# A change to a kernel

A Trainium2 kernel in raw Bass. Each change is traced through the code before it is run; then its result is given, and at the end why.

## The inputs

From the reference program:

~~~python
D_MODEL = 1024
BATCH = 1
SEQ = 512
DEPTH = 2
N_A_LAYERS = DEPTH // 2
N_B_LAYERS = DEPTH - N_A_LAYERS
CONV_WIDTH = 3
N_HEADS = 16
HEAD_DIM = D_MODEL // N_HEADS
N_KV_HEADS = 4
GQA_GROUP = N_HEADS // N_KV_HEADS
CMP_BLOCK = 32
CMP_STRIDE = 16
CMP_HIDDEN = 4 * HEAD_DIM
SEL_BLOCK = 64
SEL_TOP = 16
WINDOW = 512
Q_BLOCK = 128
N_EXPERTS = 16
N_GROUPS = 4
EXPERTS_PER_GROUP = N_EXPERTS // N_GROUPS
TOP_K = 2
D_FF_EXPERT = D_MODEL // 2
ALPHA = (2 * DEPTH) ** 0.25
BETA = (8 * DEPTH) ** -0.25
LN_EPS = 1e-5
NEG = -1e30
FORCE = 1e9
kernel_name = "hybrid_shortconv_nsa_yoco_moe"
_drawn_inputs = setup_inputs
def setup_inputs(seed: int = 0) -> dict:
    key = jax.random.key(seed)
    ks = jax.random.split(key, 24)
    f32 = jnp.float32
    D = D_MODEL
    nrm = lambda k, shape, s: jax.random.normal(k, shape, f32) * s
    gate_pattern = jnp.repeat(jnp.array([0.0, 0.0, 1.0, 0.0, 0.0, 1.0], f32), D)
    return {
        "x": nrm(ks[0], (BATCH, SEQ, D), 1.0),
        "c": nrm(ks[1], (BATCH, D), 1.0),
        "ada_w": nrm(ks[2], (DEPTH, D, 6 * D), 0.1 * D ** -0.5),
        "ada_b": gate_pattern[None, :] + nrm(ks[3], (DEPTH, 6 * D), 0.02),
        "ln_g": 1.0 + nrm(ks[4], (DEPTH, 2, D), 0.02),
        "ln_b": nrm(ks[5], (DEPTH, 2, D), 0.02),
        "conv_w_in": nrm(ks[6], (N_A_LAYERS, D, 3 * D), D ** -0.5),
        "conv_w": nrm(ks[7], (N_A_LAYERS, CONV_WIDTH, D), CONV_WIDTH ** -0.5),
        "conv_b": nrm(ks[8], (N_A_LAYERS, D), 0.02),
        "conv_w_out": nrm(ks[9], (N_A_LAYERS, D, D), BETA * D ** -0.5),
        "w_kv": nrm(ks[10], (D, 6 * N_KV_HEADS * HEAD_DIM), D ** -0.5),
        "cmp_pe": nrm(ks[11], (2, CMP_BLOCK, HEAD_DIM), 0.02),
        "cmp_w1": nrm(ks[12], (2, CMP_BLOCK * HEAD_DIM, CMP_HIDDEN), (CMP_BLOCK * HEAD_DIM) ** -0.5),
        "cmp_b1": nrm(ks[13], (2, CMP_HIDDEN), 0.02),
        "cmp_w2": nrm(ks[14], (2, CMP_HIDDEN, HEAD_DIM), CMP_HIDDEN ** -0.5),
        "cmp_b2": nrm(ks[15], (2, HEAD_DIM), 0.02),
        "w_qg": nrm(ks[16], (N_B_LAYERS, D, N_HEADS * HEAD_DIM + 3 * N_HEADS), D ** -0.5),
        "b_g": nrm(ks[17], (N_B_LAYERS, 3 * N_HEADS), 0.02),
        "w_o": nrm(ks[18], (N_B_LAYERS, N_HEADS * HEAD_DIM, D), BETA * (N_HEADS * HEAD_DIM) ** -0.5),
        "router_w": nrm(ks[19], (D, N_EXPERTS), D ** -0.5),
        "router_bias": nrm(ks[20], (N_EXPERTS,), 0.01),
        "w_gu": nrm(ks[21], (DEPTH, N_EXPERTS, D, 2 * D_FF_EXPERT), D ** -0.5),
        "w_down": nrm(ks[22], (DEPTH, N_EXPERTS, D_FF_EXPERT, D), BETA * D_FF_EXPERT ** -0.5),
    }
def setup_inputs(seed=0):
    import zlib
    import numpy as np
    out = dict(_drawn_inputs(seed))
    spreads = {}
    factors = {'cmp_pe': 13.681, 'cmp_b1': 5.288, 'cmp_b2': 4.704, 'b_g': 26.675}
    for name, (base, spread) in spreads.items():
        noise = np.random.default_rng([zlib.crc32(name.encode()), seed]).standard_normal(out[name].shape)
        drawn = base * np.exp(spread * noise) if base else spread * noise
        out[name] = __import__('jax').numpy.asarray(drawn.astype(out[name].dtype))
    for name, factor in factors.items():
        out[name] = (out[name] * factor).astype(out[name].dtype)
    return out
~~~

## The kernel

This version passes the check below. Parts that the changes do not touch are left out, as marked.

~~~python
from contextlib import ExitStack
import concourse.bass as bass
from concourse import mybir
F32 = mybir.dt.float32
F32R = mybir.dt.float32r
BF16 = mybir.dt.bfloat16
U32 = mybir.dt.uint32
ALU = mybir.AluOpType
ACT = mybir.ActivationFunctionType
AX_X = mybir.AxisListType.X
P = 128
BANK = 512
D = 1024
SEQ = 512
DEPTH = 2
KD = D // P
TT = SEQ // P
NH, HD, NKV = 16, 64, 4
GQA = NH // NKV
NCMP, CMP_STRIDE, CMP_BLOCK = 31, 16, 32
NE, NG, EPG, FF = 16, 4, 4, 512
# ... lines 22 to 24 left out
BLK = 2048
NRAW = 6
NSPLIT = 3
# ... lines 28 to 33 left out
def hybrid_trunk(nc, x, c, ada_w, ada_b, ln_g, ln_b, conv_w_in, conv_w, conv_b, conv_w_out,
# ... lines 35 to 49 left out
    B_KV = B_MOE[0] + NE * EBLK
    B_KVG = [B_KV, B_KV + 2, B_KV + 6]
# ... lines 52 to 58 left out
    with ExitStack() as ctx:
# ... lines 60 to 64 left out
        def at(name, shape, dt, offset):
            return nc.alloc_sbuf_tensor_at(name, shape, dt, offset=offset)
# ... lines 67 to 80 left out
            def at(self, value):
                return self.sem, self.base + value
        w_lo_at = place[0]
        raw = new("raw", [P, NRAW, BLK], F32)
        w_lo = at("w_lo", [P, NRAW, BLK], F32R, w_lo_at)
        w_hi_at = place[0]
        w_hi = new("w_hi", [P, NSPLIT, BLK], F32R)
        KB = 1024
# ... lines 89 to 94 left out
        ident = new("ident", [P, P], F32)
# ... lines 96 to 109 left out
        mod_cols = new("mod_cols", [P, 6, KD], F32)
# ... lines 111 to 113 left out
        xt = at("xt", [P, TT, D], F32, X0)
        z = at("z", [P, 4, SEQ + 2], F32, X0)
        ct = at("ct", [P, 4, SEQ], F32, X0 + 4 * (SEQ + 2) * 4)
        u_hi = at("u_hi", [P, KD, SEQ], F32R, U0)
        u_lo = at("u_lo", [P, KD, SEQ], F32R, U0 + 16 * KB)
        u_t = at("u_t", [P, KD, SEQ], F32, U0 + 16 * KB)
# ... lines 120 to 135 left out
        bank = [ctx.enter_context(nc.psum_tensor(f"bank{i}", [P, BANK], F32)) for i in range(8)]
        raw_in = [sem(f"raw_in{i}") for i in range(NRAW)]
        hi_done, lo_done, blk_used = sem("hi_done"), sem("lo_done"), sem("blk_used")
# ... lines 139 to 149 left out
        x_full = sem("x_full")
# ... lines 151 to 166 left out
        def row_free(eng, *keys):
            for key in keys:
                eng.sem_inc(row_used[row_slot(key)], 1)
# ... lines 170 to 183 left out
        def mm3(o, lh, ll, rh, rl, start, stop):
            nc.tensor.matmul(o, lh, rl, start=start, stop=False)
            nc.tensor.matmul(o, ll, rh, start=False, stop=False)
            return nc.tensor.matmul(o, lh, rh, start=False, stop=stop)
# ... lines 188 to 244 left out
        def pro_load(sp, n):
            h, v, part = n // 4, (SC1, SH1)[n // 2 % 2], n % 2
# ... lines 247 to 251 left out
        def pro_macs(dve, n):
            h, v, part = n // 4, n // 2 % 2, n % 2
            a = acc[:, v, h * BANK:(h + 1) * BANK]
            dve.wait_ge(*pro_in[n % 4].at(16 * (n // 4 + 1)))
            for kk in range(4):
# ... lines 257 to 259 left out
                else:
                    dve.wait_ge(*pro_mac.at(4 * n + kk))
# ... lines 262 to 292 left out
        def pro_copy_act(act):
            for k in range(4, KD):
                act.wait_ge(*pro_turned.at(k + 1))
                nc.scalar.activation(u_t[:, k, :], bank[4 + k % 4][:], ACT.Copy).then_inc(pro_act.sem, 1)
        def pro_parts_act(act, h):
            for k in range(4 * h, 4 * h + 4):
# ... lines 299 to 306 left out
                nc.scalar.activation(u_t[:, k, :], src, ACT.Copy, scale=acol[:, k:k + 1]).then_inc(pro_act.sem, 1)
# ... lines 308 to 321 left out
        def ada_loads(pool, s, j):
# ... lines 323 to 330 left out
            pool.dma_start((s.accs[0:1, n % s.n_acc, :] if s.bias is None else s.bias[0:1, :]), ada_b[l:l + 1, v * D:(v + 1) * D]).then_inc(s.bias_in.sem, 16)
# ... lines 332 to 377 left out
        def mod_sums(pe, s, j, banks):
# ... lines 379 to 382 left out
            for h in range(2):
                m = nc.tensor.matmul(banks[h][0:1, :], ones_col[:, 0:1],
                                     s.accs[:, n % s.n_acc, h * BANK:(h + 1) * BANK], start=True, stop=True)
            m.then_inc(s.summed.sem, 1)
        def mod_rows(act, s, j, banks):
# ... lines 388 to 391 left out
            dst = s.row[0:1, n % s.n_acc, :] if s.bias is None else s.row[0:1, :]
            for h in range(2):
                nc.scalar.activation(dst[:, h * BANK:(h + 1) * BANK], banks[h][0:1, :],
                                     ACT.Copy).then_inc(s.row_made.sem, 1)
        class Turn:
            def __init__(self, ready=None, banks=(4, 5, 6, 7), split=True):
                self.banks = banks
                self.ready = ready or Count("turn_ready", TT)
                self.turned = Count("turn_turned", 2 * TT)
                self.hi, self.lo = Count("turn_hi", 2 * TT), Count("turn_lo", 2 * TT * split)
        def turn_pe(pe, s, src, i):
            pe.wait_ge(*s.ready.at(i + 1))
            for h in range(2):
                n = 2 * i + h
                if n >= 4:
                    pe.wait_ge(*s.lo.at(n - 3))
                for q in range(4):
                    t = nc.tensor.transpose(bank[s.banks[n % 4]][:, q * P:(q + 1) * P],
                                            src[:, (4 * h + q) * P:(4 * h + q + 1) * P], ident[:])
                t.then_inc(s.turned.sem, 1)
        def turn_act(act, s, dst_hi, i):
            for h in range(2):
                n = 2 * i + h
                act.wait_ge(*s.turned.at(n + 1))
                nc.scalar.activation(dst_hi[:, 4 * h:4 * h + 4, i * P:(i + 1) * P],
                                     bank[s.banks[n % 4]][:].rearrange("p (k t) -> p k t", k=4),
                                     ACT.Copy).then_inc(s.hi.sem, 1)
        def turn_pe_plain(pe, s, src, i):
            pe.wait_ge(*s.ready.at(i + 1))
            for h in range(2):
                n = 2 * i + h
                if n >= 4:
                    pe.wait_ge(*s.hi.at(n - 3))
                for q in range(4):
# ... lines 426 to 459 stand in the diff
                n = 2 * i + h
                dve.wait_ge(*s.hi.at(n + 1))
                part = (slice(None), slice(4 * h, 4 * h + 4), slice(i * P, (i + 1) * P))
                nc.vector.tensor_tensor(dst_lo[part], bank[s.banks[n % 4]][:].rearrange("p (k t) -> p k t", k=4),
                                        dst_hi[part].bitcast(F32), ALU.subtract).then_inc(s.lo.sem, 1)
        def modulate(dve, s, l, sc, sh, i):
            if i == 0:
                wait_row(dve, ("mod", l, sc))
                wait_row(dve, ("mod", l, sh))
            if i >= 2:
                dve.wait_ge(*s.turned.at(2 * (i - 1)))
            u = us[:, i % 2, :]
            m = nc.vector.scalar_tensor_tensor(out=u, in0=row(("mod", l, sc)), scalar=1.0, in1=xt[:, i, :],
                                               op0=ALU.add, op1=ALU.mult)
            link(dve, dve_n, dve_step, m)
            m = nc.vector.tensor_tensor(u, u, row(("mod", l, sh)), ALU.add).then_inc(s.ready.sem, 1)
            if i == TT - 1:
                dve.wait_ge(*s.ready.at(TT))
                row_free(dve, ("mod", l, sc), ("mod", l, sh))
        class Norm:
            def __init__(self, l, w):
                self.l, self.w, self.gate = l, w, ("mod", l, (G1, G2)[w])
                (self.stat, self.root, self.coef, self.norm, self.gain, self.done) = (
                    Count("ln_" + n, TT) for n in ("stat", "root", "coef", "norm", "gain", "done"))
        def norm_stats(dve, s, i):
            for h in range(2):
                b = nc.vector.bn_stats(ln_stat[:, i, 6 * h:6 * h + 6], xt[:, i, h * BANK:(h + 1) * BANK])
                b.then_inc(dve_step, 1)
                dve_n[0] += 1
            dve.wait_ge(dve_step, dve_n[0])
            nc.vector.bn_aggr(ln_mv[:, i, 0:2], ln_stat[:, i, :].rearrange("p (a b) -> p a b", b=6)
                              ).then_inc(s.stat.sem, 1)
        def norm_root(act, s, i):
            act.wait_ge(*s.stat.at(i + 1))
            nc.scalar.activation(ln_mv[:, i, 2:3], ln_mv[:, i, 1:2], ACT.Sqrt, bias=eps_col[:, 0:1]
                                 ).then_inc(s.root.sem, 1)
        def norm_coef(dve, s, i):
            dve.wait_ge(*s.root.at(i + 1))
            link(dve, dve_n, dve_step, nc.vector.reciprocal(ln_mv[:, i, 3:4], ln_mv[:, i, 2:3]))
            nc.vector.tensor_scalar(ln_mv[:, i, 4:5], ln_mv[:, i, 0:1], ln_mv[:, i, 3:4], -1.0, ALU.mult,
                                    ALU.mult).then_inc(s.coef.sem, 1)
        def norm_apply(act, s, i):
            act.wait_ge(*s.coef.at(i + 1))
            nc.scalar.activation(xt[:, i, :], xt[:, i, :], ACT.Identity, bias=ln_mv[:, i, 4:5],
                                 scale=ln_mv[:, i, 3:4]).then_inc(s.norm.sem, 1)
        def norm_rows_pool(pool, s, turn):
            wait_row(pool, ("g", s.l, s.w))
            wait_row(pool, ("b", s.l, s.w))
            pool.wait_ge(*turn.lo.at(2 * TT))
            for i in range(TT):
                nc.gpsimd.tensor_tensor(xt[:, i, :], xt[:, i, :], row(("g", s.l, s.w)), ALU.mult).then_inc(s.gain.sem, 1)
                pool.wait_ge(*s.gain.at(i + 1))
                nc.gpsimd.tensor_tensor(xt[:, i, :], xt[:, i, :], row(("b", s.l, s.w)), ALU.add).then_inc(s.done.sem, 1)
# ... lines 513 to 517 left out
        def norm_last_dve(dve, s, i):
            if i == 0:
                wait_row(dve, ("g", s.l, s.w))
                wait_row(dve, ("b", s.l, s.w))
            dve.wait_ge(*s.stat.at(i + 1))
            nc.vector.scalar_tensor_tensor(out=xt[:, i, :], in0=xt[:, i, :], scalar=ln_mv[:, i, 0:1],
                                           in1=row(("g", s.l, s.w)), op0=ALU.subtract, op1=ALU.mult).then_inc(s.gain.sem, 1)
            dve.wait_ge(*s.root.at(i + 1))
            nc.vector.reciprocal(ln_mv[:, i, 3:4], ln_mv[:, i, 2:3]).then_inc(s.coef.sem, 1)
            dve.wait_ge(*s.gain.at(i + 1))
            dve.wait_ge(*s.coef.at(i + 1))
            nc.vector.scalar_tensor_tensor(out=xt[:, i, :], in0=xt[:, i, :], scalar=ln_mv[:, i, 3:4],
                                           in1=row(("b", s.l, s.w)), op0=ALU.mult, op1=ALU.add).then_inc(s.done.sem, 1)
        norms = {(l, w): Norm(l, w) for l in range(DEPTH) for w in range(2)}
        turn_u, turn_moe0, turn_x, turn_q, turn_moe1 = (
# ... lines 533 to 538 left out
        def proj_pe(pe, s, b0, free, between):
            for n in range(2):
                for kh in range(2):
                    b = b0 + 2 * n + kh
                    pe.wait_ge(lo_done, b + 1)
                    if kh == 0:
                        free(n)
                    wh = w_hi[:, b % NSPLIT, :].rearrange("p (k n) -> p k n", k=4)
                    wl = w_lo[:, b % NRAW, :].rearrange("p (k n) -> p k n", k=4)
                    if n == 1 and kh == 0:
                        cols_pe(pe, moes[0])
                    for i in range(TT):
                        if n == 0 and kh == 1 and i == 0:
                            pe.wait_ge(conv_lo, 2 * 4)
                        if n == 1 and kh == 0 and i == TT - 1:
                            pe.wait_ge(*moes[0].pre.at(1))
# ... lines 555 to 559 left out
                        if kh == 1 and i < TT - 1:
                            m.then_inc(s.mm.sem, 1)
                        if n == 0 and kh == 1 and i == 1:
                            between()
                    m.then_inc(blk_used, 1)
        def proj_residual(dve, s, ln, n, i):
            if n == 0 and i == 0:
                wait_row(dve, ln.gate)
            if i < TT - 1:
                dve.wait_ge(*s.mm.at((TT - 1) * n + i + 1))
            else:
                dve.wait_ge(blk_used, s.b0 + 2 * n + 2)
# ... lines 572 to 578 left out
        conv_c, conv_z, conv_t, conv_v, conv_hi, conv_lo = (sem("conv_" + n) for n in ("c", "z", "t", "v", "hi", "lo"))
# ... lines 580 to 585 left out
        def conv_product(eng, g, m):
            if m < 3:
                eng.wait_ge(conv_mm, 3 * g + m + 1)
            else:
                eng.wait_ge(blk_used, conv_order.index((g, 1)) + 1)
        def conv_pe(pe):
            for b in range(N_CIN):
# ... lines 593 to 597 left out
                pe.wait_ge(lo_done, b + 1)
                wh = w_hi[:, b % NSPLIT, :].rearrange("p (k n) -> p k n", k=4)
                wl = w_lo[:, b % NRAW, :].rearrange("p (k n) -> p k n", k=4)
                for m in range(4):
# ... lines 602 to 608 left out
                    for kk in range(4):
# ... lines 610 to 612 left out
                        c_ = slice(m * P, (m + 1) * P)
                        mm = mm3(conv_bank(g, m)[:], wh[:, kk, c_], wl[:, kk, c_], u_hi[:, k, :], u_lo[:, k, :],
                                 start=(k == 0), stop=(k == KD - 1))
                    if kh == 1 and m < 3:
                        mm.then_inc(conv_mm, 1)
# ... lines 618 to 622 left out
                mm.then_inc(blk_used, 1)
# ... lines 624 to 631 left out
        def conv_act(act):
            for b in range(N_CIN):
                g, kh = conv_order[b]
                half, part = g // 3, g % 3
# ... lines 636 to 638 left out
                if kh == 1:
                    if part == 0:
                        for m in range(4):
# ... lines 642 to 646 left out
                            nc.scalar.activation(ct[:, m, :], conv_bank(g, m)[:], ACT.Copy).then_inc(conv_c, 1)
                    if part == 1:
                        for m in range(4):
                            q = 4 * half + m
                            act.wait_ge(conv_z, q + 1)
                            nc.scalar.activation(ct[:, m, :], z[:, m, 2:2 + SEQ], ACT.Identity,
                                                 bias=small[:, C_CB + q:C_CB + q + 1],
                                                 scale=small[:, C_CW + 16 + q:C_CW + 17 + q]).then_inc(conv_t, 1)
                    if part == 2:
                        for m in range(4):
                            q = 4 * half + m
                            act.wait_ge(conv_v, q + 1)
                            nc.scalar.activation(v_hi[:, q, :], ct[:, m, :], ACT.Copy).then_inc(conv_hi, 1)
# ... lines 660 to 669 left out
        def conv_dve(dve):
            for b in range(N_CIN):
                g, kh = conv_order[b]
                half, part = g // 3, g % 3
# ... lines 674 to 716 left out
        def front_dve(dve, s, proj, b0, times):
            l, ln = s.l, s.ln0
# ... lines 719 to 791 left out
        PAIRS = NE // 2
# ... lines 793 to 861 left out
        moes = [Moe(l) for l in range(DEPTH)]
# ... lines 863 to 1043 left out
        def step_hi(act, s, pair, p, i):
            b, slot, used, hslot = step_block(s, pair, p, i)
            if not isinstance(b, int) or b < B_END:
                act.wait_ge(raw_in[slot], 16 * used + 16)
                act.wait_ge(blk_used, b - NSPLIT + 1)
                nc.scalar.activation(w_hi[:, hslot, :], raw[:, slot, :], ACT.Copy).then_inc(hi_done, 1)
        def step_lo(dve, s, pair, p, i):
            b, slot, _, hslot = step_block(s, pair, p, i)
            if not isinstance(b, int) or b < B_END:
                dve.wait_ge(hi_done, b + 1)
                nc.vector.tensor_tensor(w_lo[:, slot, :], raw[:, slot, :], w_hi[:, hslot, :].bitcast(F32),
                                        ALU.subtract).then_inc(lo_done, 1)
        def gate_up(pe, s, pair, p, i, q, j):
            b, slot, _, hslot = step_block(s, pair, p, i)
            pe.wait_ge(lo_done, b + 1)
            for kk in range(2):
                k = 2 * j + kk
                for h in range(2):
                    c_ = slice(kk * D + h * FF, kk * D + (h + 1) * FF)
# ... lines 1063 to 1065 left out
        def expert_pe(pe, s, pair, p, last=False):
# ... lines 1067 to 1090 left out
            for j in range(2):
                b, slot, _, hslot = step_block(s, pair, p, j + (2 if last else 4))
                pe.wait_ge(lo_done, b + 1)
                for kk in range(2):
                    k = 2 * j + kk
                    for h in range(2):
                        c_ = slice(kk * D + h * BANK, kk * D + (h + 1) * BANK)
# ... lines 1098 to 1100 left out
        def expert_act(act, s, pair, p, last=False):
# ... lines 1102 to 1122 left out
            act.wait_ge(blk_used, s.b0 + EBLK * (e + 1) + (0 if last else 2))
# ... lines 1124 to 1130 left out
        def expert_dve(dve, s, pair, p, last=False):
# ... lines 1132 to 1136 left out
            else:
                dve.wait_ge(blk_used, s.b0 + EBLK * (NE - 1))
# ... lines 1139 to 1181 left out
        class Over:
            def __init__(self, l):
                (self.weights_in, self.gate_up, self.silu, self.h, self.turned, self.ht, self.down,
                 self.added, self.step) = (
                    sem(f"over{l}_" + n) for n in ("weights_in", "gate_up", "silu", "h", "turned", "ht",
# ... lines 1187 to 1195 left out
        def over_sp(sp, s):
            o = overs[s.l]
            with if_over(sp, s):
                sp.wait_ge(blk_used, s.b0 + EBLK * NE)
# ... lines 1200 to 1205 left out
        def over_pe(pe, s):
            o = overs[s.l]
            with if_over(pe, s):
                pe.wait_ge(*s.y_made.at(NE))
                with pe.Fori(0, NE) as e:
                    pe.wait_ge(o.weights_in, 32 * e + 32)
                    for i in range(TT):
# ... lines 1213 to 1223 left out
                        m.then_inc(o.turned, 1)
# ... lines 1225 to 1232 left out
        def over_act(act, s):
            o = overs[s.l]
            with if_over(act, s):
                with act.Fori(0, NE) as e:
                    for i in range(TT):
                        act.wait_ge(o.gate_up, TT * e + i + 1)
                        nc.scalar.activation(over_sg[:], bank[0][:], ACT.Silu).then_inc(o.silu, 1)
                        act.wait_ge(o.turned, TT * e + i + 1)
# ... lines 1241 to 1243 left out
        def over_dve(dve, s):
# ... lines 1245 to 1248 left out
            with if_over(dve, s):
                dve.wait_ge(blk_used, s.b0 + EBLK * NE)
# ... lines 1251 to 1270 left out
                wait_row(dve, s.ln.gate)
# ... lines 1272 to 1276 left out
        def moe_sp(sp, s, next_blocks):
# ... lines 1278 to 1288 left out
            with sp.Fori(1, PAIRS - 1) as pair:
                step_load(sp, s, pair, 0)
                step_load(sp, s, pair, 1)
            step_load(sp, s, PAIRS - 1, 0)
            step_load(sp, s, PAIRS - 1, 1, last=True)
# ... lines 1294 to 1296 left out
        def moe_pool(pool, s):
            for p in range(2):
                pool.wait_ge(*s.u_out[p].at(32))
            for e in range(NE):
                gather(pool, s, e // 2, e % 2)
                if e == 2:
                    row_load(pool, ("mod", s.l, G2))
                    pool.wait_ge(*s.ln0.done.at(TT))
                    row_free(pool, ("g", s.l, 0), ("b", s.l, 0))
                    row_load(pool, ("g", s.l, 1))
                    row_load(pool, ("b", s.l, 1))
            for p in range(2):
                pool.wait_ge(*s.y_out[p].at(16 * (PAIRS - p)))
# ... lines 1310 to 1314 left out
                                            in_offset=bass.IndirectOffsetOnAxis(ap=yrow[:, k, i:i + 1], axis=0)
                                            ).then_inc(s.yg_in[i].sem, 16)
            if s.l == 0:
                norm_rows_pool(pool, s.ln, turn_x)
        def moe_act(act, s):
            act.wait_ge(*s.exp_in.at(1))
            nc.scalar.activation(aff[:], aff[:], ACT.Exp).then_inc(s.expd.sem, 1)
            rows_act(act, s, 0, 0)
            begin_act(act, s)
# ... lines 1324 to 1335 stand in the diff
            dve.wait_ge(*s.listed.at(1))
            one_hot(dve, s, 0, 0)
            one_hot(dve, s, 0, 1)
            list_dve(dve, s, 0, 0)
            list_dve(dve, s, 0, 1)
            x_rows_dve(dve, s, 0)
            x_rows_dve(dve, s, 1)
            rows_dve(dve, s, 0, 0)
            x_rows_dve(dve, s, 2)
            x_rows_dve(dve, s, 3)
            places_dve(dve, s)
            begin_dve(dve, s)
            all_experts(dve, expert_dve, s)
# ... lines 1349 to 1370 stand in the diff
            y = us[:, i % 2, :]
            for h in range(2):
                c_ = slice(h * BANK, (h + 1) * BANK)
                m = nc.vector.tensor_tensor(y[:, c_], bank[2 * (i % 2) + h][:], row(s.ln.gate)[:, c_], ALU.mult)
            m.then_inc(s.gated.sem, 1)
            dve.wait_ge(*s.gated.at(i + 1))
            nc.vector.scalar_tensor_tensor(out=xt[:, i, :], in0=xt[:, i, :], scalar=ALPHA, in1=y, op0=ALU.mult,
                                           op1=ALU.add).then_inc(s.res.sem, 1)
            dve.wait_ge(*s.res.at(i + 1))
        def combine_pe(pe, s, i):
# ... lines 1381 to 1383 left out
            if i >= 2:
                pe.wait_ge(*s.gated.at(i - 1))
            for h in range(2):
                c_ = slice(h * BANK, (h + 1) * BANK)
                o = bank[2 * (i % 2) + h][:]
                nc.tensor.matmul(o, dg[:, 2 * i, :], yg[2 * i][:, c_], start=True, stop=False)
                nc.tensor.matmul(o, dg[:, 2 * i + 1, :], yg[2 * i + 1][:, c_], start=False, stop=False)
            if i == 0:
                pe.wait_ge(*s.y_made.at(NE))
            for h in range(2):
                c_ = slice(h * BANK, (h + 1) * BANK)
                m = nc.tensor.matmul(bank[2 * (i % 2) + h][:], woh_t[:, i, :], ye[:, 1, c_], start=False, stop=True)
            m.then_inc(s.comb.sem, 1)
        def moe_pe(pe, s, proj):
            front_pe(pe, s, proj)
            places_pe(pe, s)
            list_pe(pe, s, 0, 0)
            list_pe(pe, s, 0, 1)
            pe.wait_ge(*s.turn.hi.at(2 * TT))
            pe.wait_ge(*s.tok_made.at(2))
            rows_pe(pe, s, 0, 0)
            begin_pe(pe, s)
            all_experts(pe, expert_pe, s)
# ... lines 1407 to 1416 stand in the diff
        VW = HD
        vsw = at("vsw", [P, 2, TT, NKV, VW], F32, S0)
        S1 = S0 + (2 * TT * NKV * VW * 4 + 31) // 32 * 32
        kct = at("kct", [P, 4, SEQ], F32, S1)
        fl = at("fl", [P, 16, NC4], F32, S1 + 8 * KB)
        fl_lo = at("fl_lo", [P, 16, NC4], F32R, S1 + 8 * KB)
        fl_hi = at("fl_hi", [P, 16, NC4], F32R, S1 + 16 * KB)
        q2 = at("q2", [P, 2, GQA, SEQ], F32R, S1)
        vo0 = at("vo0", [P, 2, SEQ], F32R, S1 + 16 * KB)
        prob = at("prob", [P, 3, SEQ], F32, S1 + 20 * KB)
        prob_t = at("prob_t", [P, 3, SEQ], F32, S1 + 26 * KB)
        k2 = at("k2", [P, NKV, 4, SEQ], F32R, V0)
        vo = at("vo", [P, NKV, 4, SEQ], F32R, V0)
# ... lines 1430 to 1434 left out
        gate_t = at("gate_t", [P, SEQ], F32, S1 + 14 * KB)
# ... lines 1436 to 1459 left out
        prob_ct = at("prob_ct", [P, SEQ], F32, A0 + 10 * KB)
        vb2 = at("vb2", [P, HD], F32, S1 + 3 * KB + 512)
        kv_mm, kv_copy, kv_khi, kv_klo, kv_v = (sem("kv_" + n) for n in ("mm", "copy", "khi", "klo", "v"))
        fl_made, fl_hi_made, fl_lo_made = sem("fl_made"), sem("fl_hi"), sem("fl_lo")
        att_in, att_const = sem("att_in"), sem("att_const")
        gelu_made, kc_mm, kcf_made, kc_hi_made, kc_made = (sem(n) for n in ("gelu_made", "kc_mm", "kcf_made",
                                                                            "kc_hi_made", "kc_made"))
        wg_in, wg_hi_made, wg_lo_made, gate_mm, gate_sum, gate_sig, gate_made = (
            sem(n) for n in ("wg_in", "wg_hi_made", "wg_lo_made", "gate_mm", "gate_sum", "gate_sig", "gate_made"))
# ... lines 1469 to 1499 stand in the diff
                pe.wait_ge(kv_v, 4)
            for kh in range(2):
                b = B_KVG[g] + kh
# ... lines 1503 to 1534 stand in the diff
                if m < 3:
                    act.wait_ge(kv_mm, m + 1)
                else:
                    act.wait_ge(blk_used, B_KVG[0] + 2)
                nc.scalar.activation(kct[:, m, :], bank[m][:], ACT.Copy).then_inc(kv_copy, 1)
        def k_hi_act(act, g):
            for m in range(2):
                act.wait_ge(kv_mm, 3 + 5 * (g - 1) + m + 1)
                src = bank[kbanks[g][m]]
                for h in range(2):
                    part = slice(h * HD, (h + 1) * HD)
                    for o in range(2):
                        a = nc.scalar.activation(k2[o * HD:(o + 1) * HD, 2 * m + h, g - 1, :],
                                                 src[part, :], ACT.Copy)
                    a.then_inc(kv_khi, 1)
        def k_lo_dve(dve, g):
            for m in range(2):
                src = bank[kbanks[g][m]]
                for h in range(2):
                    dve.wait_ge(kv_khi, 4 * (g - 1) + 2 * m + h + 1)
                    part = slice(h * HD, (h + 1) * HD)
                    for o in range(2):
                        a = nc.vector.tensor_tensor(k2[o * HD:(o + 1) * HD, 2 * m + h, 2 + g - 1, :],
                                                    src[part, :], k2[part, 2 * m + h, g - 1, :].bitcast(F32),
                                                    ALU.subtract)
                    a.then_inc(kv_klo, 1)
        def v_dve(dve, g):
            for i in range(TT):
                if i < TT - 1:
                    dve.wait_ge(kv_mm, 3 + 5 * (g - 1) + 2 + i + 1)
                else:
                    dve.wait_ge(blk_used, B_KVG[g] + 2)
                nc.vector.tensor_copy(vsw[:, g - 1, i, :, :],
                                      bank[vbanks[g][i]][:, 0:2 * P].rearrange("p (h d) -> p h d", d=HD)
                                      ).then_inc(kv_v, 1)
        def flat_dve(dve, i):
            dve.wait_ge(kv_copy, 2 * i + 2)
            if i:
                dve.wait_ge(fl_hi_made, 1)
                dve.wait_ge(blk_used, B_CMP[0] + 2)
# ... lines 1575 to 1586 left out
        def flat_act(act, i):
            act.wait_ge(fl_made, i + 1)
            if i:
                act.wait_ge(blk_used, B_CMP[0] + 2)
            nc.scalar.activation(fl_hi[:], fl[:], ACT.Copy).then_inc(fl_hi_made, 1)
# ... lines 1592 to 1596 left out
        def compress_pe(pe, i, kh):
            if kh == 0:
                pe.wait_ge(fl_lo_made, i + 1)
                if i == 0:
                    pe.wait_ge(kv_copy, 4)
# ... lines 1602 to 1604 left out
            pe.wait_ge(lo_done, b + 1)
            wh = w_hi[:, b % NSPLIT, :].rearrange("p (k n) -> p k n", n=HC * P)
            wl = w_lo[:, b % NRAW, :].rearrange("p (k n) -> p k n", n=HC * P)
            for kk in range(8):
                k = 8 * kh + kk
                for hc in range(HC):
                    c_ = slice(hc * P, (hc + 1) * P)
                    mm = mm3(cmp_bank(i, hc)[:, 0:NC4], wh[:, kk, c_], wl[:, kk, c_], fl_hi[:, k, :],
                             fl_lo[:, k, :], start=(k == 0), stop=(k == 15))
            mm.then_inc(blk_used, 1)
        def compress_out_pe(pe, i):
            if i == 0:
                pe.wait_ge(att_in, 16 * 3)
                pe.wait_ge(*turn_q.lo.at(2 * TT))
            pe.wait_ge(gelu_made, 2 * (i + 1))
            if i == 0:
                for hc in range(HC):
                    mm = nc.tensor.matmul(bank[2][0:HD, 0:NC4], w2[:, 0, hc, :], h1[:, 0, hc, :],
                                          start=(hc == 0), stop=(hc == HC - 1))
            else:
                for h in range(NKV):
                    for hc in range(HC):
                        mm = nc.tensor.matmul(bank[3][0:NCMP, h * HD:(h + 1) * HD],
                                              h1[:, 1, hc, h * NCMP:(h + 1) * NCMP], w2[:, 1, hc, :],
                                              start=(hc == 0), stop=(hc == HC - 1))
            mm.then_inc(kc_mm, 1)
        def gelu_act(act, i):
            act.wait_ge(blk_used, B_CMP[i] + 2)
            for hc in range(HC):
                nc.scalar.activation(h1[:, i, hc, :], cmp_bank(i, hc)[:, 0:NC4], ACT.Gelu_apprx_tanh,
                                     bias=small[:, C_B1 + 2 * i + hc:C_B1 + 2 * i + hc + 1]).then_inc(gelu_made, 1)
# ... lines 1636 to 1656 left out
        SCALE = HD ** -0.5
        def gate_pe(pe):
            pe.wait_ge(*turn_q.lo.at(2 * TT))
# ... lines 1660 to 1664 left out
        def q_pe(pe):
            pe.wait_ge(kv_klo, 8)
# ... lines 1667 to 1678 left out
        def q_part_pe(pe, g, c_, k):
            b = B_Q + g
            if k == 0:
                pe.wait_ge(lo_done, b + 1)
                if g == 1 and c_ == 0:
                    pe.wait_ge(gate_sum, 1)
                elif g:
                    pe.wait_ge(q_lo, 4 * g + 2 * c_)
# ... lines 1687 to 1689 left out
            if k == KD - 1:
                m.then_inc(blk_used if c_ else q_mm, 1)
        def q_heads_act(act, g, c_):
            if c_ == 0:
                act.wait_ge(q_mm, g + 1)
            else:
                act.wait_ge(blk_used, B_Q + g + 1)
            for h in range(2):
                part = slice(h * HD, (h + 1) * HD)
                nc.scalar.activation(q2[part, g % 2, 2 * c_ + h, :], q_bank(g, c_)[part, :], ACT.Copy,
                                     scale=SCALE).then_inc(q_hi, 1)
        def q_heads_dve(dve, g, c_):
            for h in range(2):
                dve.wait_ge(q_hi, 4 * g + 2 * c_ + h + 1)
                part, other = slice(h * HD, (h + 1) * HD), slice((1 - h) * HD, (2 - h) * HD)
# ... lines 1705 to 1707 left out
        def wg_act(act):
            act.wait_ge(wg_in, 16)
            nc.scalar.activation(wg_hi[:], wg[:], ACT.Copy).then_inc(wg_hi_made, 1)
# ... lines 1711 to 1713 left out
        def q_act(act):
            act.wait_ge(gate_mm, 1)
            nc.scalar.activation(gate_t[0:3 * NH, :], bank[6][0:3 * NH, :], ACT.Copy).then_inc(gate_copied, 1)
# ... lines 1717 to 1722 left out
        def q_dve(dve):
# ... lines 1724 to 1729 left out
            dve.wait_ge(*turn_q.turned.at(2 * TT))
# ... lines 1731 to 1755 left out
        def scores_pe(pe, u):
# ... lines 1757 to 1760 left out
            if is_cmp(u):
# ... lines 1762 to 1764 left out
                for i in range(TT):
                    for h in range(GQA):
# ... lines 1767 to 1769 left out
                        m = nc.tensor.matmul(o_, q, kc2_lo[:, g, :], start=False, stop=(i == TT - 1 and h == GQA - 1),
                                             skip_group_check=True)
# ... lines 1772 to 1788 left out
        def values_pe(pe, us_):
# ... lines 1790 to 1793 left out
            if kind == 0:
                if pair >= 2:
                    pe.wait_ge(att_olo, pair - 1)
                for x in range(2):
                    nc.tensor.matmul(o[x * HD:(x + 1) * HD, :], vcz[:, g, hh_ + x, :], prob_ct[:], start=True, stop=False,
                                     skip_group_check=True)
# ... lines 1800 to 1808 left out
        def o_hi_act(act, pair):
            act.wait_ge(att_v, 5 * pair + 5)
            nc.scalar.activation(v_chunk(pair, 0), bank[5 + pair % 2][:], ACT.Copy).then_inc(att_oh, 1)
# ... lines 1812 to 1839 left out
        def out_tile_pe(pe, n, kh, i):
            b = B_O + 2 * n + kh
            if i == 0:
                pe.wait_ge(lo_done, b + 1)
# ... lines 1844 to 1850 left out
            if n == 1 and kh == 0 and i == TT - 1:
                pe.wait_ge(*moes[1].pre.at(1))
            o = bank[wo.banks[4 * n + i]]
            wh = w_hi[:, b % NSPLIT, :].rearrange("p (k n) -> p k n", k=4)
            wl = w_lo[:, b % NRAW, :].rearrange("p (k n) -> p k n", k=4)
# ... lines 1856 to 1862 left out
            if i == TT - 1:
                m.then_inc(blk_used, 1)
            elif kh == 1:
                m.then_inc(wo.mm.sem, 1)
# ... lines 1867 to 1899 left out
        def exp_act(act, u):
# ... lines 1901 to 1908 left out
            for q, (br, i, c0) in enumerate(PIECES[kind]):
                w = (i + 1) * P
                m = nc.scalar.activation(prob[:, n % 3, c0:c0 + w], bank[u % 3][:, c0:c0 + w], ACT.Exp,
                                         bias=snm[:, u % 4, q:q + 1], accum_out=asum[:, u % 4, q:q + 1])
            m.then_inc(att_exp, 1)
        def probs_act(act, u):
# ... lines 1915 to 1924 left out
            nc.scalar.activation(dst, bank[3 + u % 2][:], ACT.Copy).then_inc(att_tc, 1)
# ... lines 1926 to 1992 left out
        def scale_pool(pool, u):
# ... lines 1994 to 1997 left out
            else:
                for q, (br, i, c0) in enumerate(PIECES[kind]):
                    part = prob[:, n % 3, c0:c0 + (i + 1) * P]
                    gate = gates[:, i, GQA * g + hh_, 1 + br:2 + br]
                    m = nc.gpsimd.tensor_scalar(part, part, rsum[:, u % 4, q:q + 1], gate, ALU.mult, ALU.mult)
            m.then_inc(att_sc, 1)
        def attention_pool(pool):
            pool.wait_ge(*turn_q.ready.at(TT))
            nc.gpsimd.memset(vcz[:], 0.0).then_inc(vcz_made, 1)
            pool.wait_ge(vcz_made, 1)
            pool.wait_ge(kc_made, 3)
            for r in range(GQA):
                nc.gpsimd.tensor_copy(vcz[32 * r:32 * r + NCMP, :, r, :], vc[0:NCMP, :, :]).then_inc(vcz_made, 1)
# ... lines 2011 to 2017 stand in the diff
            kv_pe(pe, 2)
            pe.wait_ge(gelu_made, 2)
            turn_pe(pe, turn_q, us[:, 0, :], 0)
            pe.wait_ge(kv_v, 8)
            turn_pe(pe, turn_q, us[:, 1, :], 1)
            compress_pe(pe, 1, 0)
            turn_pe(pe, turn_q, us[:, 0, :], 2)
            turn_pe(pe, turn_q, us[:, 1, :], 3)
# ... lines 2026 to 2031 left out
        def att_act(act):
            split_hi(act, B_KVG[0] + NSPLIT)
            kct_act(act)
            split_hi(act, B_KVG[0] + 1 + NSPLIT)
            flat_act(act, 0)
            split_hi(act, B_KVG[1] + NSPLIT)
            k_hi_act(act, 1)
            split_hi(act, B_KVG[1] + 1 + NSPLIT)
# ... lines 2040 to 2043 left out
            split_hi(act, B_KVG[2] + NSPLIT)
            wg_act(act)
            k_hi_act(act, 2)
            split_hi(act, B_KVG[2] + 1 + NSPLIT)
            turn_act(act, turn_q, u_hi, 0)
            turn_act(act, turn_q, u_hi, 1)
            split_hi(act, B_CMP[1] + NSPLIT)
            turn_act(act, turn_q, u_hi, 2)
            turn_act(act, turn_q, u_hi, 3)
# ... lines 2053 to 2057 left out
            front_act(act, moes[1], B_O)
# ... lines 2059 to 2116 left out
        def att_sp(sp):
# ... lines 2118 to 2120 left out
            for i in range(TT):
                sp.wait_ge(*norms[0, 1].done.at(i + 1))
                sp.dma_start(scratch["x"][i * P:(i + 1) * P, :], xt[:, i, :]).then_inc(x_saved, 16)
# ... lines 2124 to 2129 left out
            sp.wait_ge(blk_used, B_Q)
# ... lines 2131 to 2136 left out
            for i in range(TT):
                sp.dma_start(xt[:, i, :], scratch["x"][i * P:(i + 1) * P, :]).then_inc(x_back, 16)
        block = ctx.enter_context(nc.Block())
        @block.sync
        def _(sp):
# ... lines 2142 to 2144 left out
            sp.dma_start(xt[:, :, 0:BANK], x_tiles[:, :, 0:BANK]).then_inc(x_in, 16)
# ... lines 2146 to 2148 left out
            sp.dma_start(xt[:, :, BANK:D], x_tiles[:, :, BANK:D]).then_inc(x_in2.sem, 16)
# ... lines 2150 to 2160 left out
            for i in range(TT):
                sp.dma_start(xt[:, i, :], x[0, i * P:(i + 1) * P, :]).then_inc(x_back, 16)
# ... lines 2163 to 2165 left out
            for i in range(TT):
                sp.wait_ge(*norms[1, 1].done.at(i + 1))
                sp.dma_start(out[0, i * P:(i + 1) * P, :], xt[:, i, :]).then_inc(stored, 16)
            sp.wait_ge(stored, 16 * (TT + DEPTH))
        @block.gpsimd
        def _(pool):
# ... lines 2172 to 2177 left out
            pool.wait_ge(blk_used, N_CIN)
# ... lines 2179 to 2271 left out
~~~

## The check

Each version is built for the chip and then run in the instruction-level simulator with its race detector on. The run must end, and the outputs must be finite and agree with the reference within bounds. A version can fail by a data race, a semaphore race, a deadlock, NaN or inf, wrong values, a read of memory that it has not written, or a refusal by the build. The simulator fills memory that was never written with NaN and refuses most reads of bytes that still belong to an earlier tile.

## Change 1, to the kernel above

~~~diff
--- before.py
+++ after.py
@@ -426,34 +426,35 @@
                     t = nc.tensor.transpose(bank[s.banks[n % 4]][:, q * P:(q + 1) * P],
                                             src[:, (4 * h + q) * P:(4 * h + q + 1) * P], ident[:])
                 t.then_inc(s.turned.sem, 1)
-        def turn_pe_cols(pe, s, i):
-            pe.wait_ge(*s.ready.at(i + 1))
-            for h in range(2):
-                n = 2 * i + h
-                if n >= 4:
-                    pe.wait_ge(x_full, n - 3)
-                for q in range(4):
-                    t = nc.tensor.transpose(bank[s.banks[n % 4]][:, q * P:(q + 1) * P],
-                                            xt[:, i, (4 * h + q) * P:(4 * h + q + 1) * P], ident[:])
+        def turn_pair_pe(pe, s, half):
+            pe.wait_ge(*s.ready.at(2 * half + 2))
+            for c in range(4):
+                if half:
+                    pe.wait_ge(x_full, c + 1)
+                for k in (2 * c, 2 * c + 1):
+                    for ti in range(2):
+                        col0 = k % 2 * 2 * P + ti * P
+                        t = nc.tensor.transpose(bank[s.banks[c]][:, col0:col0 + P],
+                                                xt[:, 2 * half + ti, k * P:(k + 1) * P], ident[:])
                 t.then_inc(s.turned.sem, 1)
-        def turn_act_cols(act, s, g, b, i):
-            t = slice(i * P, (i + 1) * P)
-            for h in range(2):
-                n = 2 * i + h
-                act.wait_ge(*s.turned.at(n + 1))
-                for q in range(4):
-                    k = 4 * h + q
-                    m = nc.scalar.activation(u_t[:, k, t], bank[s.banks[n % 4]][:, q * P:(q + 1) * P], ACT.Identity,
-                                             bias=b[:, k:k + 1], scale=g[:, k:k + 1])
+        def turn_pair_act(act, s, g, b, half):
+            t = slice(half * 2 * P, (half + 1) * 2 * P)
+            for c in range(4):
+                act.wait_ge(*s.turned.at(4 * half + c + 1))
+                for k in (2 * c, 2 * c + 1):
+                    m = nc.scalar.activation(u_t[:, k, t], bank[s.banks[c]][:, k % 2 * 2 * P:(k % 2 + 1) * 2 * P],
+                                             ACT.Identity, bias=b[:, k:k + 1], scale=g[:, k:k + 1])
                 m.then_inc(x_full, 1)
-            for h in range(2):
-                act.wait_ge(x_full, 2 * i + h + 1)
-                nc.scalar.activation(u_hi[:, 4 * h:4 * h + 4, t], u_t[:, 4 * h:4 * h + 4, t], ACT.Copy).then_inc(s.hi.sem, 1)
-        def turn_dve_cols(dve, s, i):
-            t = slice(i * P, (i + 1) * P)
-            for h in range(2):
-                part = (slice(None), slice(4 * h, 4 * h + 4), t)
-                dve.wait_ge(*s.hi.at(2 * i + h + 1))
+        def hi_pair_act(act, s, half):
+            t = slice(half * 2 * P, (half + 1) * 2 * P)
+            for c in range(4):
+                act.wait_ge(x_full, 4 * half + c + 1)
+                nc.scalar.activation(u_hi[:, 2 * c:2 * c + 2, t], u_t[:, 2 * c:2 * c + 2, t], ACT.Copy).then_inc(s.hi.sem, 1)
+        def lo_pair_dve(dve, s, half, banks):
+            t = slice(half * 2 * P, (half + 1) * 2 * P)
+            for c in banks:
+                part = (slice(None), slice(2 * c, 2 * c + 2), t)
+                dve.wait_ge(*s.hi.at(4 * half + c + 1))
                 nc.vector.tensor_tensor(u_lo[part], u_t[part], u_hi[part].bitcast(F32), ALU.subtract).then_inc(s.lo.sem, 1)
         def turn_dve(dve, s, dst_hi, dst_lo, i):
             for h in range(2):
@@ -1324,12 +1325,27 @@
             all_experts(act, expert_act, s)
             over_act(act, s)
             step_hi(act, s, PAIRS - 1, 1, 4)
+            if s.l == 0:
+                tail_act(act, s)
+                return
             for i in range(TT):
                 norm_root(act, s.ln, i)
-                if s.l == 0:
-                    norm_apply(act, s.ln, i)
-                    turn_act_cols(act, turn_x, mod_cols[:, 4, :], mod_cols[:, 5, :], i)
             step_hi(act, s, PAIRS - 1, 1, 5)
+            step_hi(act, s, PAIRS - 1, 1, 6)
+        def tail_act(act, s):
+            g, b = mod_cols[:, 4, :], mod_cols[:, 5, :]
+            step_hi(act, s, PAIRS - 1, 1, 5)
+            for i in range(2):
+                norm_root(act, s.ln, i)
+                norm_apply(act, s.ln, i)
+            turn_pair_act(act, turn_x, g, b, 0)
+            norm_root(act, s.ln, 2)
+            norm_apply(act, s.ln, 2)
+            hi_pair_act(act, turn_x, 0)
+            norm_root(act, s.ln, 3)
+            norm_apply(act, s.ln, 3)
+            turn_pair_act(act, turn_x, g, b, 1)
+            hi_pair_act(act, turn_x, 1)
             step_hi(act, s, PAIRS - 1, 1, 6)
         def moe_dve(dve, s):
             route_dve(dve, s)
@@ -1349,22 +1365,29 @@
             over_dve(dve, s)
             step_lo(dve, s, PAIRS - 1, 1, 4)
             wait_row(dve, s.ln.gate)
+            if s.l == 0:
+                tail_dve(dve, s)
+                return
             for i in range(TT):
-                if i >= 1 and s.l == 0:
-                    norm_coef(dve, s.ln, i - 1)
                 end_residual(dve, s, i)
                 norm_stats(dve, s.ln, i)
                 if i == TT - 1:
                     row_free(dve, s.ln.gate)
-                if s.l == 1:
-                    norm_last_dve(dve, s.ln, i)
-                elif i >= 2:
-                    turn_dve_cols(dve, turn_x, i - 2)
-            if s.l == 0:
-                norm_coef(dve, s.ln, TT - 1)
-                turn_dve_cols(dve, turn_x, TT - 2)
-                turn_dve_cols(dve, turn_x, TT - 1)
+                norm_last_dve(dve, s.ln, i)
             step_lo(dve, s, PAIRS - 1, 1, 5)
+            step_lo(dve, s, PAIRS - 1, 1, 6)
+        def tail_dve(dve, s):
+            for i in range(TT):
+                end_residual(dve, s, i)
+                norm_stats(dve, s.ln, i)
+                if i == TT - 1:
+                    row_free(dve, s.ln.gate)
+                norm_coef(dve, s.ln, i)
+                if i == 1:
+                    step_lo(dve, s, PAIRS - 1, 1, 5)
+                if i >= 2:
+                    lo_pair_dve(dve, turn_x, 0, range(2 * i - 4, 2 * i - 2))
+            lo_pair_dve(dve, turn_x, 1, range(4))
             step_lo(dve, s, PAIRS - 1, 1, 6)
         def end_residual(dve, s, i):
             dve.wait_ge(*s.comb.at(i + 1))
@@ -1407,10 +1430,12 @@
             over_pe(pe, s)
             for i in range(TT):
                 combine_pe(pe, s, i)
-                if s.l == 0 and i >= 1:
-                    turn_pe_cols(pe, turn_x, i - 1)
+                if s.l == 0 and i == 2:
+                    turn_pair_pe(pe, turn_x, 0)
             if s.l == 0:
-                turn_pe_cols(pe, turn_x, TT - 1)
+                kv_first_pe(pe, 0, 0)
+                turn_pair_pe(pe, turn_x, 1)
+                kv_first_pe(pe, 1, 0)
         SEL, WIN = 0, 1
         HC = 2
         NC4 = NKV * NCMP
@@ -1469,31 +1494,31 @@
         gate_copied, gate_turned = sem("gate_copied"), sem("gate_turned")
         q_mm, q_hi, q_lo = sem("q_mm"), sem("q_hi"), sem("q_lo")
         x_saved = sem("x_saved")
-        def kv_first_pe(pe, kh, wh, wl):
-            if kh == 0:
-                pe.wait_ge(*moes[0].gated.at(TT))
-                for m in range(4):
+        def kv_first_pe(pe, kh, half):
+            b = B_KVG[0] + kh
+            pe.wait_ge(lo_done, b + 1)
+            wh = w_hi[:, b % NSPLIT, :].rearrange("p (k n) -> p k n", k=4)
+            wl = w_lo[:, b % NRAW, :].rearrange("p (k n) -> p k n", k=4)
+            t = slice(half * 2 * P, (half + 1) * 2 * P)
+            pe.wait_ge(*turn_x.lo.at(TT * half + 2 * kh + 2))
+            for m in range(4):
+                if kh == 0 and half == 0:
+                    pe.wait_ge(*moes[0].gated.at(3 + m // 2))
                     nc.tensor.matmul(bank[m][:], identb[:], before_b[:, 0:1].to_broadcast([P, SEQ]), start=True, stop=False,
                                      skip_group_check=True)
-            for half in range(2) if kh == 0 else (None,):
-                if half is None:
-                    t = slice(0, SEQ)
-                else:
-                    pe.wait_ge(*turn_x.lo.at(TT * (half + 1)))
-                    t = slice(half * 2 * P, (half + 1) * 2 * P)
-                for m in range(4):
-                    c_ = slice(m * P, (m + 1) * P)
-                    for kk in range(4):
-                        k = 4 * kh + kk
-                        nc.tensor.matmul(bank[m][:, t], wh[:, kk, c_], u_lo[:, k, t], start=False, stop=False,
-                                         skip_group_check=True)
-                        nc.tensor.matmul(bank[m][:, t], wl[:, kk, c_], u_hi[:, k, t], start=False, stop=False,
-                                         skip_group_check=True)
-                        mm = nc.tensor.matmul(bank[m][:, t], wh[:, kk, c_], u_hi[:, k, t], start=False,
-                                              stop=(k == KD - 1), skip_group_check=True)
-                    if kh == 1 and m < 3:
-                        mm.then_inc(kv_mm, 1)
-            mm.then_inc(blk_used, 1)
+                c_ = slice(m * P, (m + 1) * P)
+                for kk in range(4):
+                    k = 4 * kh + kk
+                    nc.tensor.matmul(bank[m][:, t], wh[:, kk, c_], u_lo[:, k, t], start=False, stop=False,
+                                     skip_group_check=True)
+                    nc.tensor.matmul(bank[m][:, t], wl[:, kk, c_], u_hi[:, k, t], start=False, stop=False,
+                                     skip_group_check=True)
+                    mm = nc.tensor.matmul(bank[m][:, t], wh[:, kk, c_], u_hi[:, k, t], start=False,
+                                          stop=(k == KD - 1), skip_group_check=True)
+                if kh == 1 and half == 1 and m < 3:
+                    mm.then_inc(kv_mm, 1)
+            if half == 1:
+                mm.then_inc(blk_used, 1)
         kbanks, vbanks = {1: (4, 5), 2: (0, 1)}, {1: (6, 7, 0, 1), 2: (4, 5, 6, 7)}
         def kv_pe(pe, g):
             if g == 2:
@@ -1503,32 +1528,28 @@
                 pe.wait_ge(lo_done, b + 1)
                 wh = w_hi[:, b % NSPLIT, :].rearrange("p (k n) -> p k n", k=4)
                 wl = w_lo[:, b % NRAW, :].rearrange("p (k n) -> p k n", k=4)
-                if g == 0:
-                    kv_first_pe(pe, kh, wh, wl)
-                    continue
-                for m in range(4 if g == 0 else 2):
+                for m in range(2):
                     for kk in range(4):
                         k = 4 * kh + kk
                         c_ = slice(m * P, (m + 1) * P)
-                        o = bank[m if g == 0 else kbanks[g][m]][:]
+                        o = bank[kbanks[g][m]][:]
                         mm = mm3(o, wh[:, kk, c_], wl[:, kk, c_], u_hi[:, k, :], u_lo[:, k, :],
                                  start=(k == 0), stop=(k == KD - 1))
-                    if kh == 1 and not (g == 0 and m == 3):
+                    if kh == 1:
                         mm.then_inc(kv_mm, 1)
-                if g:
-                    for i in range(TT):
-                        if kh == 0 and g == 1 and i == 2:
-                            pe.wait_ge(kv_copy, 2)
-                        if kh == 0 and g == 2 and i == 0:
-                            pe.wait_ge(kv_klo, 4)
-                        for kk in range(4):
-                            k = 4 * kh + kk
-                            t = slice(i * P, (i + 1) * P)
-                            mm = mm3(bank[vbanks[g][i]][:, 0:2 * P], u_hi[:, k, t], u_lo[:, k, t],
-                                     wh[:, kk, 2 * P:4 * P], wl[:, kk, 2 * P:4 * P], start=(k == 0),
-                                     stop=(k == KD - 1))
-                        if kh == 1 and i < TT - 1:
-                            mm.then_inc(kv_mm, 1)
+                for i in range(TT):
+                    if kh == 0 and g == 1 and i == 2:
+                        pe.wait_ge(kv_copy, 2)
+                    if kh == 0 and g == 2 and i == 0:
+                        pe.wait_ge(kv_klo, 4)
+                    for kk in range(4):
+                        k = 4 * kh + kk
+                        t = slice(i * P, (i + 1) * P)
+                        mm = mm3(bank[vbanks[g][i]][:, 0:2 * P], u_hi[:, k, t], u_lo[:, k, t],
+                                 wh[:, kk, 2 * P:4 * P], wl[:, kk, 2 * P:4 * P], start=(k == 0),
+                                 stop=(k == KD - 1))
+                    if kh == 1 and i < TT - 1:
+                        mm.then_inc(kv_mm, 1)
                 mm.then_inc(blk_used, 1)
         def kct_act(act):
             for m in range(4):
@@ -2011,7 +2032,8 @@
             for u in range(NU):
                 scale_pool(pool, u)
         def att_pe(pe):
-            kv_pe(pe, 0)
+            kv_first_pe(pe, 0, 1)
+            kv_first_pe(pe, 1, 1)
             kv_pe(pe, 1)
             compress_pe(pe, 0, 0)
             compress_pe(pe, 0, 1)
~~~

### Trace

1. The hunks, in order.
 - `turn_pe_cols`/`turn_act_cols`/`turn_dve_cols` become `turn_pair_pe`, `turn_pair_act`, `hi_pair_act`, `lo_pair_dve`: a half is 256 tokens and a bank holds two k chunks. They touch `s.banks[c]`, `xt`, `u_t`, `u_hi`, `u_lo`, `x_full` and turn_x's `turned`, `hi`, `lo`.
 - `moe_act`: layer 0 goes to `tail_act`, with `step_hi` 5 moved ahead of the norms.
 - `moe_dve`: layer 0 goes to `tail_dve`, with `norm_coef(i)` in the same trip and `step_lo` 5 at i=1.
 - `moe_pe`: `turn_pair_pe` 0 after combine 2, then `kv_first_pe(0,0)`, `turn_pair_pe` 1, `kv_first_pe(1,0)`.
 - `kv_first_pe`: one call per (kh, half), banks 0-3, new `lo` and `gated` thresholds, `blk_used` only at half 1.
 - `kv_pe`: its g=0 branch is gone. `att_pe` calls `kv_first_pe(0,1)` and `(1,1)`.

2. Shapes and columns. `col0 = k % 2 * 2 * P + ti * P`: k=0 gives 0 and 128, k=1 gives 256 and 384; k=7 (c=3, ti=1) gives 384. ACT reads `k % 2 * 2 * P:(k % 2 + 1) * 2 * P`, 256 columns, into `u_t[:, k, t]` with t=0:256 or 256:512. Columns 0-127 hold tile 2*half and 128-255 tile 2*half+1, matching t. The last column is 512, one full 2 KiB bank. Per-partition bias and scale stay `b[:, k:k+1]` and `g[:, k:k+1]`. The layout agrees with the old one.

3. Counts. `turned`: 4 per half, total 8 = 2*TT. `x_full`: 4 per half, total 8, as before (two per tile). `hi` and `lo`: 8 each, equal to the Count sizes. `pool.wait_ge(*turn.lo.at(2 * TT))` can still be met exactly.

4. Does half 1 overwrite a bank of half 0 that ACT still reads? PE waits `x_full >= c+1` for bank c. The increment sits on the second activation, k=2c+1, and ScalarE is a strict FIFO, so the k=2c read is over too. For c=0 the threshold is 1, for c=3 it is 4. ACT in turn waits `turned >= 4*half+c+1`; matmuls complete in program order, so the last transpose covers the other three. No bank is shared at one time.

5. Banks 0-3 between combine and `kv_first_pe(0,0)`. Combine i writes `bank[2*(i%2)+h]`: i=2 uses 0,1 and i=3 uses 2,3. The old wait was gated.at(4); the new one is `gated.at(3 + m // 2)`: m=0,1 wait 3 and m=2,3 wait 4. `gated` 3 is raised by the DVE's second read for i=2, so banks 0 and 1 are free; DVE may then be reading 2 and 3 for i=3 while PE writes 0 and 1, which are different banks. Value 4 releases 2 and 3. The relaxation is exact.

6. Accumulation over four calls. The `start=True` matmul covers all 512 columns of bank m at kh=0, half=0 only. Afterwards every matmul on that bank has `start=False`. The Trainium skill's PSUM page says a `first_mm` clears its bank by quadrant, and that later matmuls add where the bit is set; no later `first_mm` matmul hits one of banks 0-3 before that bank's evacuation (the half-1 transposes hit banks 4-7). So the sums survive between calls. `stop` falls on k=7. Each half of each bank gets k=0..3 from kh=0 and k=4..7 from kh=1: complete.

7. Are the `lo` thresholds right? `TT * half + 2 * kh + 2`: (0,0)→2, (1,0)→4, (0,1)→6, (1,1)→8. `lo` rises once per c, covering k=2c and 2c+1. DVE order is half 0 c=0,1 (i=2), c=2,3 (i=3), then half 1 c=0..3. So 2 means k=0..3, 4 means k=4..7, and likewise for half 1. `lo` implies `hi`, since `lo_pair_dve` waits on it, so `u_hi` is covered. During (1,0) ACT and DVE may write columns 256:512 while PE reads 0:256, and during (0,0) they may write chunks k=4..7 while PE reads k=0..3: disjoint bytes.

8. In-place `u_t`/`u_lo`, same offset. `hi_pair_act` reads `u_t` after x_full, and DVE overwrites after `hi`. The half-0 region's first write comes after combine 2, no earlier than the old schedule for tile 1 and later than for tile 0, so no earlier tenant is newly hit by this move.

9. Weight blocks. Two blocks are now live across calls. The last expert's down blocks use step index 2 and 3, and `att_act` continues at `B_KVG[0] + NSPLIT`, so 4,5,6 are taken as B_KV, +1, +2 (`step_block` is left out). `step_hi` for B_KV+1 waits blk_used >= B_KV-1, for B_KV+2 blk_used >= B_KV; neither needs a kv block consumed. B_KV+3 reuses B_KV's `w_hi` slot and waits B_KV+1. That increment is now at (0,1), after the block's last use in both halves; (1,1) gives B_KV+2. The order of increments is kept, and `kv_mm` gets m=0..2 only at (1,1), when the sums are complete; `kct_act` takes m=3 from `blk_used`.

10. Does a cycle of waits arise? ACT: step_hi 5, root0, apply0, root1, apply1, pair_act 0, root2, apply2, hi_pair 0, root3, apply3, pair_act 1, hi_pair 1, step_hi 6. DVE trips 0 and 1 need comb 1,2 and roots 1,2. Trip 0 stat1 → root0 → coef0 → apply0 runs through, and trip 1 likewise. At DVE `step_lo` 5 `hi_done` has come from ACT's first instruction. PE: combine 2 waits gated 1, then `turn_pair_pe` 0 needs ready 2 = apply1, met.

11. Middle and end. ACT pair_act 0 finishes, and root2 needs stat3, from comb3 (combine 2), met. Coef2 then apply2, hi_pair 0; DVE `lo` 1,2 follow. Trip 3 needs combine 3, issued after pair 0, with gated 2 met. Stat4, root3, coef3, apply3; DVE gives `lo` 3,4. PE (0,0) needs lo 2, gated 4 and B_KV split, all met. Pair 1 needs ready 4, met, then (1,0). ACT pair 1 and hi pair 1; DVE half 1; PE (0,1),(1,1). The chain ends without a loop. SP's wait for the B_KV+1 load is left out; the split also needs the moe's blocks only.

12. `xt` hazards. ACT normalises tile i in place after `coef`, hence after that tile's `bn_stats`. PE reads tiles 2*half and 2*half+1 after `ready`. Pool's in-place gain waits lo 8, which follows all transposes through turned, x_full, hi. The order is closed.

13. DVE same-engine reads. `norm_coef(i)` right after `norm_stats(i)` reads `ln_mv[:, i, 0:1]` from `bn_aggr`. The skill's VectorE page warns that DRAIN does not make that safe. Here `dve.wait_ge(*s.root.at(i + 1))` needs ACT's root, which waits `stat.at(i + 1)`, so the aggregate has landed. The reciprocal passes through `link`, unchanged.

14. kv_pe(1) reuses banks 4-7 and 0,1. After (1,1), lo 8 implies ACT has read banks 4-7, and its existing `kv_copy` wait guards 0 and 1. Layer 1's paths keep their old order: roots, then steps 5 and 6, and `norm_last_dve`. `kv_first_pe` is defined before any engine block calls `moe_pe`, so the name resolves.

15. Weighing: no fault is met. The riskiest new access is the PE's write into banks 0 and 1 while DVE still handles tile 3, closed by `gated.at(3 + m // 2)`. What stays unseen are the load waits and `step_block`. The forecast is a pass.

Verdict before the run: it passes the check (chance of passing: 87 in 100).

### Result

The version passed the check. It also gave the right result on a Trainium2 chip.

## Why change 1 passed

A near version deadlocked:

~~~text
DeadlockException: Deadlock detected!
simulate(): machine quiescent with 37 timeline(s) still parked — deadlock:
  core 0 I-1071: parked on SemWait { wait: SyncWait { sync_type: semaphore, id: 139, ant_name: Some("turn_lo"), wait_mode: sem_ge_imm, wait_value: Some(16), wait_reg: None }, receive_overhead_ns: 35 }
  core 0 I-2103: parked on SemWait { wait: SyncWait { sync_type: semaphore, id: 150, ant_name: Some("ln_coef"), wait_mode: sem_ge_imm, wait_value: Some(7), wait_reg: None }, receive_overhead_ns: 8 }
[cut]
~~~

From that version to this one:

~~~diff
--- before.py
+++ after.py
@@ -451,7 +451,7 @@
                 act.wait_ge(x_full, 4 * half + c + 1)
                 nc.scalar.activation(u_hi[:, 2 * c:2 * c + 2, t], u_t[:, 2 * c:2 * c + 2, t], ACT.Copy).then_inc(s.hi.sem, 1)
-        def lo_pair_dve(dve, s, half):
+        def lo_pair_dve(dve, s, half, banks):
             t = slice(half * 2 * P, (half + 1) * 2 * P)
-            for c in range(4):
+            for c in banks:
                 part = (slice(None), slice(2 * c, 2 * c + 2), t)
                 dve.wait_ge(*s.hi.at(4 * half + c + 1))
@@ -1381,6 +1381,4 @@
                 end_residual(dve, s, i)
                 norm_stats(dve, s.ln, i)
-                if i == 2:
-                    lo_pair_dve(dve, turn_x, 0)
                 if i == TT - 1:
                     row_free(dve, s.ln.gate)
@@ -1388,5 +1386,7 @@
                 if i == 1:
                     step_lo(dve, s, PAIRS - 1, 1, 5)
-            lo_pair_dve(dve, turn_x, 1)
+                if i >= 2:
+                    lo_pair_dve(dve, turn_x, 0, range(2 * i - 4, 2 * i - 2))
+            lo_pair_dve(dve, turn_x, 1, range(4))
             step_lo(dve, s, PAIRS - 1, 1, 6)
         def end_residual(dve, s, i):
~~~

The easiest break is the DVE's order in `tail_dve`. `hi_pair_act(act, turn_x, 0)` stands after `norm_apply(act, s.ln, 2)` on ACT, and that apply opens with `act.wait_ge(*s.coef.at(i + 1))`: coef 3 for i=2. So `norm_coef(dve, s.ln, i)` for tile 2 must come before any DVE wait on half 0's `hi`. It does: `lo_pair_dve(dve, turn_x, 0, range(2 * i - 4, 2 * i - 2))` follows `norm_coef` in trips 2 and 3.

The near version called `lo_pair_dve(dve, turn_x, 0)` at i == 2 ahead of `norm_coef`. DVE then waits `s.hi.at(1)`, ACT waits coef 3, and neither can move. The message's `ln_coef` wait for 7 fits this: four counts from the earlier norm plus 3, so I-2103 is likely tile 2's `norm_apply`. I-1071 on `turn_lo` for 16 is likely a consumer downstream, such as Pool's `pool.wait_ge(*turn.lo.at(2 * TT))`. The cut message does not show DVE's own parked wait.

The deciding rule comes from the code: the wait values, and each queue running in program order. The other change, splitting the four banks over two trips, spreads the subtraction; the placement after `norm_coef` removes the cycle.

The trace in hindsight. The forecast was right. Step 11 decided it: "Coef2 then apply2, hi_pair 0; DVE `lo` 1,2 follow" is exactly the order the near version broke, and step 10 set out ACT's sequence first. Step 15 named the write to banks 0 and 1 as riskiest; the near run points instead to the coef-before-hi order, which step 11 had closed.

Steps 9 and 11 rested on the left-out `step_block` and load waits. Steps 4, 6, 10, 12 and 14 assume `turn_x`'s banks or ready count, whose construction is left out, and step 13 relies on the unseen body of `link`. The pass settles these doubts for the simulator, and the chip result was also right.

To carry over. When two engines' per-tile loops are reordered into halves, list each queue's waits in program order and check that the value the other engine needs for its next tile is produced before the first wait on work which that engine issues after that tile.
